# A change to a kernel

A Trainium2 kernel in raw Bass. Each change is traced through the code before it is run; then its result is given, and at the end why.

## The inputs

From the reference program:

~~~python
D_MODEL = 1024
BATCH = 1
SEQ = 256
DEPTH = 2
DEC_BATCH = 8
DEC_SEQ = 4
PAST_LEN = 256
PAGE_SIZE = 128
HEAD_DIM = 64
N_HEADS_A = D_MODEL // HEAD_DIM
MOBA_BLOCK = 256
MOBA_TOPK = 3
MOBA_QCHUNK = 128
DIL_GROUPS = ((128, 1), (512, 4), (2048, 16))
N_GROUPS_B = len(DIL_GROUPS)
N_HEADS_B = D_MODEL // (2 * HEAD_DIM)
W_MAX = max(w for w, _ in DIL_GROUPS)
ROT_DIM = HEAD_DIM // 4
ROPE_THETA = 500000.0
ATTN_SCALE = HEAD_DIM ** -0.5
D_FF = 2816
N_EXPERTS = 8
TOP_K = 2
D_FF_EXPERT = 3584
MOE_BLOCK = 128
N_A_LAYERS = DEPTH // 2
N_B_LAYERS = DEPTH - N_A_LAYERS
N_DENSE = (DEPTH + 1) // 2
N_MOE = DEPTH // 2
RMS_EPS = 1e-6
kernel_name = 'yoco_moba_dilated_moe_step'
~~~

The reference program's inputs, by name, type and shape:

~~~text
x_prompt: float32 [1, 256, 1024]
x_sample: float32 [8, 4, 1024]
cache_a_k: float32 [1, 20, 128, 16, 64]
cache_a_v: float32 [1, 20, 128, 16, 64]
cache_b_k: float32 [8, 256, 8, 64]
cache_b_v: float32 [8, 256, 8, 64]
page_table: int32 [8, 2]
norm_attn_a: float32 [1, 1024]
w_qkv_a: float32 [1, 1024, 3072]
qnorm_a: float32 [1, 64]
knorm_a: float32 [1, 64]
w_o_a: float32 [1, 1024, 1024]
norm_kv_b: float32 [1024]
w_kv_b: float32 [1024, 1024]
knorm_b: float32 [64]
norm_attn_b: float32 [1, 1024]
w_q_b: float32 [1, 1024, 1536]
qnorm_b: float32 [1, 64]
w_o_b: float32 [1, 512, 1024]
norm_ffn: float32 [2, 1024]
w_gu_dense: float32 [1, 1024, 5632]
w_down_dense: float32 [1, 2816, 1024]
w_router: float32 [1, 1024, 8]
w_gu_moe: float32 [1, 8, 1024, 7168]
w_down_moe: float32 [1, 8, 3584, 1024]
~~~

## The kernel

This version passes the check below. Parts that the changes do not touch are left out, as marked.

~~~python
import concourse.bass as bass
from concourse import mybir
from contextlib import ExitStack
F32 = mybir.dt.float32
F32R = mybir.dt.float32r
I32 = mybir.dt.int32
ALU = mybir.AluOpType
ACT = mybir.ActivationFunctionType
AXX = mybir.AxisListType.X
AXXY = mybir.AxisListType.XY
P = 128
D = 1024
KD = D // P
SEQ = 256
NSEQ, QLEN = 8, 4
NSAMP = NSEQ * QLEN
T = SEQ + NSAMP
PAST = 256
PAGE = 128
NPHYS = 20
DH = 64
HA, HB, GB = 16, 8, 3
# ... lines 23 to 30 left out
TB = [(0, P), (P, P), (2 * P, NSAMP)]
PIECE = 2048
RAW = 6
RING = 12
SPL = 3
QKV_P, WO_P, GU_P, DN_P, KV_P, QB_P, WOB_P = 12, 4, 22, 16, 4, 6, 2
PRE = QKV_P + WO_P + GU_P + DN_P + KV_P + QB_P + WOB_P
CAP, NG = 96, 3
HALF_W = (512, 384)
# ... lines 40 to 42 left out
PER = EXP_GU + EXP_DN
EXP_SIZE = [2048] * 16 + [1536] * 16 + [1024 * c for c in DN_CHUNKS]
EXP_AT = [sum(EXP_SIZE[:q]) for q in range(PER + 1)]
OVER = 5
CONST = {}
# ... lines 48 to 54 left out
NCONST = _at
# ... lines 56 to 69 left out
def build_program(nc, io):
    ctx = ExitStack()
    with ctx:
# ... lines 73 to 75 left out
        def sem(name):
            if name not in named:
                named[name] = ctx.enter_context(nc.semaphore(name))
            return named[name]
# ... lines 80 to 84 left out
        cst = sb("cst", [P, NCONST])
# ... lines 86 to 94 left out
        def con(name, rows=P):
# ... lines 96 to 142 left out
        KS, VS, RS = 4 * 4 * T, 4 * 1024, 4 * PIECE
        A = attention("a", HA, 1, MASK_A, dict(
# ... lines 145 to 147 left out
            vraw=[(False, 80000 + VS * i) for i in range(4)] + [(True, 4 * RS + VS * i) for i in range(4)]))
        B = attention("b", HB, GB, MASK_B, dict(
            q=0, k=13824, v=18432, pt=0, pvs=27648, p=49152, vT=62976, st=29696, qblk=78848, spt=85120, mask=86656, ps=4, units=UNITS_B,
            keys=[(True, 2 * RS + KS * i) for i in range(4)] + [(False, 30720 + KS * i) for i in range(4)],
            vraw=[(True, 2 * RS + 4 * KS + VS * i) for i in range(3)] + [(False, 67584 + VS * i) for i in range(2)]))
# ... lines 153 to 188 left out
        act = at("act", 36864, [P, NG, 32 * KE])
        pm4 = at("pm4", 47616, [P, 3, NG, P])
        pmt4 = at("pmt4", 52224, [P, NG, T])
        sg = at("sg", 58368, [P, NG, 512])
        xg = at("xg", 64512, [P, NG, 32 * KD])
        out_rows = at("out_rows", 70656, [P, NG, 256])
        htok = at("htok", 12288, [P, 3, D])
        mixed = [at("mixed0", 12288, [P, 3, D]), at("mixed1", 24576, [P, 3, D])]
        zeros = at("zeros", 92928, [P, NG, 256])
        am = at("am", 78848, [P, NG, 512])
        pm = at("pm", 86016, [P, 3, P])
        xgs = at("xgs", 89088, [P, D])
        out_toks = at("out_toks", 73728, [P, D])
        rw = sb("rw", [P, KD, NE])
# ... lines 203 to 209 stand in the diff
        gslot = at("gslot", 94944, [P, 3, NE])
        rowf = at("rowf", 93184, [P, 4, 3])
        rowi = at("rowi", 93312, [P, 4, 3], I32)
# ... lines 213 to 216 left out
        h_rows = nc.dram_tensor("h_rows", (NBLK + 1, CAP, D), F32, kind="Internal").ap()
        o_rows = nc.dram_tensor("o_rows", (NBLK + 1, CAP, D), F32, kind="Internal").ap()
        h_flat, o_flat = (x.rearrange("b s d -> (b s) d") for x in (h_rows, o_rows))
        def whole(rows, i):
            return rows[i].rearrange("s d -> (s d)").rearrange("(p n) -> p n", p=P)
        def block_rows(rows, n):
            return rows[bass.ds(n, 1)].rearrange("b s d -> (b s) d")
        T_E, T_H, T_N = 0, OVER + 1, 2 * OVER + 2
        pgt = sb("pgt", [1, 2 * NSEQ], I32)
        qs = sb("qs", [P, 2])
        psum = ctx.enter_context(nc.psum_tensor("psum", [P, 8, 512], F32))
        ps = [psum[:, i, :] for i in range(8)]
        def cols(w, lo, n):
            return w[:, lo:lo + n].rearrange("(k p) n -> p k n", p=P)
        W = []
        W += [cols(io["w_qkv_a"][0], 256 * i, 256) for i in range(QKV_P)]
        W += [cols(io["w_o_a"][0], 256 * i, 256) for i in range(WO_P)]
        for i in range(GU_P // 2):
            W += [cols(io["w_gu_dense"][0], o + 256 * i, 256) for o in (0, FF)]
        for i in range(DN_P):
            W += [cols(io["w_down_dense"][0][1408 * (i % 2):1408 * (i % 2 + 1), :], P * (i // 2), P)]
# ... lines 238 to 244 left out
        hi_ready, pieces_split, pieces_used = sem("hi_ready"), sem("pieces_split"), sem("pieces_used")
# ... lines 246 to 252 left out
        def split_hi(eng, p, size):
            eng.wait_ge(raw_loaded[p % RAW], 16 * (p // RAW + 1))
            if p >= SPL:
                eng.wait_ge(pieces_used, p - SPL + 1)
# ... lines 257 to 279 left out
        P_GU = P_WO + WO_P
# ... lines 281 to 285 left out
        tiles_b = (B["pieces"], 2, 38)
# ... lines 287 to 296 left out
        def gain(name, k):
            a, _ = CONST[name]
            return cst[:, a + k:a + k + 1]
# ... lines 300 to 306 stand in the diff
            loaded = sem(f"keys_loaded{z}")
            if n >= b["kring"]:
                eng.wait_ge(sem(f"scored_{tg}"), sample_scored(b, (n - b["kring"]) // 4))
            elif b["keys_after"][slot] is not None:
# ... lines 311 to 319 stand in the diff
            tg, nj = b["tag"], b["nj"]
            if z >= 1:
                eng.wait_ge(sem(f"scored_{tg}"), sample_scored(b, z - 1))
# ... lines 323 to 325 left out
        def query_block(eng, copy, b, gr):
            tg, nj, ng, groups = b["tag"], b["nj"], b["ng"], b["nj"] // 4
# ... lines 328 to 330 left out
            else:
                eng.wait_ge(sem(f"scored_{tg}"), sample_scored(b, groups - 1))
# ... lines 333 to 341 left out
        def _(eng):
            eng.dma_start(cst[:, G0:NCONST], io["const"][:, G0:NCONST]).then_inc(sem("gains_loaded"), 16)
            eng.dma_start(xT[:, 0:KD // 2, :], io["xT"][:, 0:KD // 2, :]).then_inc(sem("x_loaded"), 16)
            eng.dma_start(xT[:, KD // 2:KD, :], io["xT"][:, KD // 2:KD, :]).then_inc(sem("x_rest"), 16)
            eng.dma_start(cst[:, F0:F0 + P], io["const"][:, F0:F0 + P]).then_inc(sem("sum_loaded"), 16)
            for p in range(2):
                load_piece(eng, p, W[p])
            for lo, hi in ((0, F0), (F0 + P, G0)):
                eng.dma_start(cst[:, lo:hi], io["const"][:, lo:hi]).then_inc(sem("const_loaded"), 16)
            for p in range(2, RAW):
# ... lines 352 to 366 stand in the diff
            eng.wait_ge(sem("spv_done_a"), 2 * A["nj"])
            for p in range(P_WO + WO_P, PRE):
                load_piece(eng, p, W[p])
# ... lines 370 to 372 left out
            def expert_piece(e, q):
                lo, hi = P * EXP_AT[q], P * EXP_AT[q + 1]
                return io["w_moe"][bass.ds(e, 1), lo:hi].rearrange("e (p n) -> p e n", p=P)
            def expert_load(n, q, e):
                slot, size = q % RING, EXP_SIZE[q % PER]
                eng.dma_start(wexp[:, slot:slot + 1, 0:size], expert_piece(e, q % PER)).then_inc(exp_loaded[slot], 16)
# ... lines 379 to 381 left out
            for n in range(4):
                key_load(eng, B, n)
            eng.wait_ge(sem("normed_b"), B["nv"])
            for n in range(4, 2 * B["nj"]):
                key_load(eng, B, n)
            eng.wait_ge(sem("scored_b"), sample_scored(B, 0))
            eng.wait_ge(sem("spv_done_b"), 2 * B["nj"])
            for q in range(2, RING):
                if q < RAW:
                    eng.wait_ge(pieces_split, PRE - RAW + q + 1)
                else:
                    eng.wait_ge(pieces_used, PRE - SPL + (q - RAW) % SPL + 1 if q < RAW + SPL else PRE)
                expert_load(0, q, 0)
            def expert_loads(n, e, e_next, h_next, last=False):
                for q in range(RING, PER if last else PER + RING):
                    eng.wait_ge(pieces_used, PER * n + PRE + q - RING + 1)
                    expert_load(n, q, e if q < PER else e_next)
                    if q == RING + 2:
                        eng.wait_ge(sem("out_copied"), n + 1)
                        eng.dma_start(block_rows(o_rows, n), out_toks[0:CAP, :])\
# ... lines 402 to 408 stand in the diff
            for n in range(NE - 2):
                expert_loads(n, n, n + 1, n + 1)
            eng.wait_ge(sem("route_ready"), 3)
# ... lines 412 to 415 left out
            with eng.Else():
                with eng.Fori(0, OVER) as t:
                    e = entry(bass.ds(t + T_E, 1), NE - 1)
                    e_next = entry(bass.ds(t + T_E + 1, 1), NE - 1)
                    h_next = entry(bass.ds(t + T_H + 1, 1), NBLK - 1)
                    expert_loads(t + NE - 1, e, e_next, h_next)
                expert_loads(OVER + NE - 1, NE - 1, None, None, last=True)
            for i in range(6):
                c, half = i // 2, i % 2
                t0, w = TB[c]
                eng.wait_ge(sem("y_added"), i + 1)
                eng.dma_start(io["y"][t0:t0 + w, 512 * half:512 * half + 512], xtok[0:w, c, 512 * half:512 * half + 512])\
# ... lines 428 to 430 left out
        def _(eng):
            eng.dma_start(pgt[0:1, :], io["page_table"]).then_inc(sem("pages_loaded"), 16)
            eng.wait_ge(sem("x_loaded"), 16)
            for k in range(POOL_SQ):
                if k == KD // 2:
                    eng.wait_ge(sem("x_rest"), 16)
                nc.gpsimd.tensor_tensor(sq[:, k], xT[:, k], xT[:, k], ALU.mult).then_inc(sem("x_squared"), 1)
            eng.wait_ge(sem("pages_loaded"), 16)
            def cosine(b, r):
                eng.wait_ge(sem(f"gained_{b['tag']}"), r + 1)
                nc.gpsimd.tensor_tensor(b["dest"][r], b["gained"][r % 4], con("cos"), ALU.mult).then_inc(sem(f"waved_{b['tag']}"), 1)
            def sine(b, r):
                eng.wait_ge(sem(f"shuffled_{b['tag']}"), r + 1)
                nc.gpsimd.tensor_tensor(sq[:, 5 + r % 3], sq[:, 5 + r % 3], con("sin"), ALU.mult).then_inc(sem(f"waved_{b['tag']}"), 1)
            def store_keys(b, out):
                k0 = 8 if b is A else 0
                for half in range(2):
                    lo, hi = b["nj"] // 2 * half, b["nj"] // 2 * (half + 1)
                    eng.wait_ge(sem(f"finished_{b['tag']}"), k0 + hi)
                    eng.dma_start(out[P * lo:P * hi, :].rearrange("(j p) t -> p j t", p=P), b["kT"][:, lo:hi, :])\
# ... lines 451 to 453 left out
            def store_values(b, out):
                eng.wait_ge(sem(f"vtok_done_{b['tag']}"), b["nj"])
                eng.dma_start(out[0:SEQ, :].rearrange("(b p) n -> p b n", p=P), b["vtok"][:, 0:2, :]).then_inc(sem(f"v_stored_{b['tag']}"), 16)
                eng.dma_start(out[SEQ:T, :], b["vtok"][0:NSAMP, 2, :]).then_inc(sem(f"v_stored_{b['tag']}"), 16)
            def value_load(b, n):
                tg, slot = b["tag"], n % b["vring"]
                z, groups = n // 4, b["nj"] // 4
                seq, lo = 4 * (z // groups) + n % 4, 512 * (z % groups)
                loaded = sem(f"vraw_loaded{z}")
                if n >= b["vring"]:
                    eng.wait_ge(sem(f"spv_done_{tg}"), n - b["vring"] + 1)
                elif b["vraw_after"][slot] is not None:
# ... lines 466 to 480 stand in the diff
                value_load(A, n)
            store_keys(A, io["ak"])
            eng.wait_ge(sem("vtok_turned_a"), 4)
            clear_queries(A)
            for n in range(A["vring"], 2 * A["nj"]):
                value_load(A, n)
            store_values(A, io["av"])
# ... lines 488 to 495 left out
            eng.dma_start(rw[:, :, :], io["w_router"][0].rearrange("(k p) e -> p k e", p=P)).then_inc(sem("router_loaded"), 16)
# ... lines 497 to 507 left out
            eng.dma_start(B["mask"][:, :], io["mask_b"]).then_inc(sem("mask_loaded_b"), 16)
# ... lines 509 to 519 left out
            eng.wait_ge(pieces_split, B["pieces"] + (B["nrot"] + B["nv"]) // 2 + 2)
            new_keys(eng, nc.gpsimd.tensor_copy, B, 0)
            eng.wait_ge(sem("new_keys_b"), 1)
            eng.wait_ge(pieces_used, PRE - SPL + 1)
# ... lines 524 to 554 left out
            eng.wait_ge(sem("rows_ready"), 6)
            eng.wait_ge(sem("route_ready"), 2)
            for c in range(3):
                w = TB[c][1]
                for i in range(2):
                    nc.gpsimd.indirect_dma_start(h_flat, bass.IndirectOffsetOnAxis(ap=rowi[0:w, i, c:c + 1], axis=0),
                                                 htok[0:w, c, :], None).then_inc(sem("rows_moved"), 16)
            eng.wait_ge(sem("rows_moved"), 96)
            eng.wait_ge(sem("last_stored"), 16)
            for i in range(2):
                for c, (t0, w) in enumerate(TB):
                    nc.gpsimd.indirect_dma_start(mixed[i][0:w, c, :], None, o_flat,
                                                 bass.IndirectOffsetOnAxis(ap=rowi[0:w, 2 + i, c:c + 1], axis=0)).then_inc(sem("rows_moved"), 16)
            for b in "ab":
                eng.wait_ge(sem(f"k_stored_{b}"), 32)
                eng.wait_ge(sem(f"v_stored_{b}"), 32)
        @block.tensor
        def _(eng):
# ... lines 573 to 600 left out
            def project(b, tiles, sources):
                nrot, nt = b["nrot"], b["nrot"] + b["nv"]
# ... lines 603 to 658 left out
            def attend(b):
                tg, nj, ng = b["tag"], b["nj"], b["ng"]
                nt = b["nrot"] + b["nv"]
                out_bank = ps[b["s_bank"]]
                def bank_free(k, g):
                    u, ring = score_unit(b, k, g), len(b["score_banks"])
                    if u < ring:
                        bank = b["score_banks"][u]
                        if bank < 4:
                            eng.wait_ge(sem(f"normed_{tg}"), b["nv"] - 3 + (bank - nt) % 4)
# ... lines 669 to 732 left out
                def sample_values(k, z):
# ... lines 734 to 742 left out
                    for s in range(4):
                        n = 4 * z + s
                        slot = n % b["vring"]
# ... lines 746 to 786 left out
            def router(part):
                if part == 0:
                    eng.wait_ge(sem("router_scaled"), 1)
                eng.wait_ge(sem("added_wob"), 4 * part + 4)
# ... lines 791 to 794 left out
            def residual(p0, tiles, tag, b, early=False):
                kn, xh, xl, tg = b["nj"], b["ohi"], b["olo"], b["tag"]
                per, groups = tiles[1], kn // 4
                first = 4 * (groups - 1)
                for m in range(2) if early else range(KD):
# ... lines 800 to 806 left out
                    for k in range(first) if early else range(first if m < 2 else 0, kn):
                        if m == 0:
                            eng.wait_ge(sem(f"o_low_{tg}"), k + 1)
                            eng.wait_ge(sem(f"so_copied_{tg}"), groups + k // 4 + 1)
# ... lines 811 to 824 left out
            for k in range(KD):
                eng.wait_ge(sem("norm_lo_ready"), norm_count("norm_f", k))
                for t in range(4):
                    slot, c = (P_GU + t // 2) % SPL, (k * 2 + t % 2) * P
# ... lines 829 to 832 left out
            for i in range(1, GU_P // 2):
                for part in range(2):
# ... lines 835 to 840 left out
                    for s in range(2):
# ... lines 842 to 846 left out
                        ins.then_inc(tile_sem(tiles_gu, 4 * i + 2 * part + s), 1)
            for m in range(KD):
                for part in range(2):
# ... lines 850 to 862 left out
                    ins.then_inc(pieces_used, 1)
# ... lines 864 to 866 left out
            def turn_rows(i):
                half, c = i % 2, i // 2
                t0, w = TB[c]
                for u in range(4):
                    ins = nc.tensor.transpose(ps[ROW_BANK[i]][0:w, u * P:(u + 1) * P], xT[:, 4 * half + u, t0:t0 + w], con("ident"))
                ins.then_inc(sem("x_turned"), 1)
# ... lines 873 to 886 left out
            for c, (t0, w) in enumerate(TB):
                for d in range(c + 1):
                    wd = TB[d][1]
# ... lines 890 to 893 left out
            for d in range(3):
                wd = TB[d][1]
                ins = nc.tensor.matmul(ps[5][:, 0:8], con("ones", wd), sel[0:wd, 0, 8 * d:8 * d + 8], start=d == 0, stop=d == 2)
            ins.then_inc(sem("placed"), 1)
            def scatter():
                eng.wait_ge(sem("pmt_copied"), NG)
                eng.wait_ge(sem("last_copied"), 2)
                for c, (t0, w) in enumerate(TB):
                    if c == 2:
                        eng.wait_ge(sem("y_added"), 2)
                    for r in range(NG):
                        for j in range(4):
                            row = slice(32 * j, 32 * j + 32)
                            ins = nc.tensor.matmul(ps[j + 4 * (c % 2)][0:w, 0:256], pmt4[row, r, t0:t0 + w],
                                                   out_rows[row, r, :], start=r == 0, stop=r == NG - 1)
                    ins.then_inc(sem("scattered"), 1)
            def one_hot_turn(r):
                if r == 0:
                    eng.wait_ge(sem("one_hot"), 2)
                if r == 2:
                    eng.wait_ge(sem("pmt_copied"), 1)
# ... lines 915 to 943 stand in the diff
                for q in range(8, EXP_GU):
                    if q == 8:
                        eng.wait_ge(sem("x_rows"), 6)
                    if q == 16:
                        eng.wait_ge(sem("silu_done"), 6 * n + NG)
                    if q == 24:
                        eng.wait_ge(sem("gated_up"), 6 * n + NG)
                    gate_or_up(n, q)
# ... lines 952 to 958 left out
                for dq in range(EXP_DN):
                    q = EXP_GU + dq
                    take_expert(n, q)
                    if dq == 0:
                        eng.wait_ge(sem("act_ready"), 6 * n + NG)
                        eng.wait_ge(sem("out_copied"), n + 1)
                        if last:
                            eng.wait_ge(sem("pmt_copied"), NG)
                    for k in range(DN_CHUNKS[dq]):
                        if kk == 16:
                            eng.wait_ge(sem("act_ready"), 6 * n + 2 * NG)
                        for r in range(NG):
# ... lines 971 to 975 left out
                    ins.then_inc(pieces_used, 1)
            eng.wait_ge(sem("one_hot"), 1)
            eng.wait_ge(sem("rows_ready"), 6)
# ... lines 979 to 990 stand in the diff
                expert_begin(n + 1)
            eng.wait_ge(sem("route_ready"), 3)
            over = eng.value_load(tab[0:1, T_N:T_N + 1], min_val=0, max_val=OVER)
# ... lines 994 to 1003 left out
        def _(eng):
            eng.wait_ge(sem("gains_loaded"), 16)
            done = [0]
            def split_upto(p):
                while done[0] <= min(p, PRE - 1):
                    src = W[done[0]]
                    split_hi(eng, done[0], src.shape[1] * src.shape[2])
                    done[0] += 1
# ... lines 1012 to 1019 left out
            def project(b, tiles, gains):
                nrot, nt, tg = b["nrot"], b["nrot"] + b["nv"], b["tag"]
# ... lines 1022 to 1049 left out
            def attend(b):
# ... lines 1051 to 1064 left out
                        eng.wait_ge(sem(f"pt_turned_{tg}"), k - b["ps"] + 1)
# ... lines 1066 to 1087 left out
                def sample_high(z):
                    eng.wait_ge(sem("picked"), b["z0"] + z + 1)
                    t0, j0 = SEQ + 16 * (z // (nj // 4)), 4 * z % nj
# ... lines 1091 to 1186 left out
            split_upto(B["pieces"] + 2)
# ... lines 1188 to 1190 left out
            split_upto(PRE - 1)
# ... lines 1192 to 1198 left out
            def copy_row(i, scaled):
                half, c = i % 2, i // 2
                w = TB[c][1]
                rows = ps[ROW_BANK[i]][0:w, :]
                eng.wait_ge(sem("x_turned"), i + 1)
                if scaled:
                    nc.scalar.activation(htok[0:w, c, 512 * half:512 * half + 512], rows, ACT.Copy, scale=mst[0:w, c, 2:3]).then_inc(sem("rows_ready"), 1)
                else:
                    nc.scalar.activation(xtok[0:w, c, 512 * half:512 * half + 512], rows, ACT.Copy).then_inc(sem("x_rows"), 1)
            copy_row(0, False)
            copy_row(1, False)
            eng.wait_ge(sem("mst_ready"), 1)
            eng.wait_ge(sem("rows_summed"), 1)
# ... lines 1212 to 1217 stand in the diff
                copy_row(i, False)
            def out_copy(i, tag):
                r0, nr = 2 * i, 2 - i
                nc.scalar.activation(out_rows[:, r0:r0 + nr, :].rearrange("p r d -> p (r d)"), ps[6 + i][:, 0:256 * nr], ACT.Copy)\
                    .then_inc(sem(tag), 1)
            def expert(n, last=False):
                def silu(half, r):
                    wd = HALF_W[half]
                    eng.wait_ge(pieces_used, PER * n + PRE + 16 * half + 8)
# ... lines 1227 to 1230 left out
                eng.wait_ge(pieces_used, PER * n + PRE)
                eng.wait_ge(sem("out_stored"), 16 * n + 16)
                for r in range(NG):
# ... lines 1234 to 1238 left out
                for r in range(NG):
                    silu(0, r)
                if last:
                    for r in range(NG):
                        eng.wait_ge(sem("one_hot_turned"), r + 1)
                        nc.scalar.activation(pmt4[:, r, :], ps[(6, 7, 6)[r]][:, 0:T], ACT.Copy).then_inc(sem("pmt_copied"), 1)
                for r in range(NG):
# ... lines 1246 to 1252 stand in the diff
            over = eng.value_load(tab[0:1, T_N:T_N + 1], min_val=0, max_val=OVER)
            def finish(last):
                expert(last, last=True)
                eng.wait_ge(pieces_used, PER * last + PER + PRE)
# ... lines 1257 to 1266 left out
        def _(eng):
# ... lines 1268 to 1270 left out
            def split_upto(p):
                while done[0] <= min(p, PRE - 1):
                    src = W[done[0]]
                    split_lo(eng, done[0], src.shape[1] * src.shape[2])
                    done[0] += 1
# ... lines 1276 to 1291 left out
            def project(b, tiles):
                nrot, nt, tg = b["nrot"], b["nrot"] + b["nv"], b["tag"]
                for m in range(nt + 3):
# ... lines 1295 to 1298 left out
                    if nrot <= m < nt:
                        eng.wait_ge(tile_sem(tiles, m), tile_count(tiles, m))
                        V.tensor_tensor(b["vT"][:, m - nrot], ps[m % 4][:, 0:T], b["rs"][:, 0], ALU.mult).then_inc(sem(f"normed_{tg}"), 1)
# ... lines 1302 to 1317 left out
                    if 0 <= m - 7 < nrot:
                        r = m - 7
                        eng.wait_ge(sem(f"spread_{tg}"), r + 1)
                        eng.wait_ge(sem(f"rotated_{tg}"), r + 1)
# ... lines 1322 to 1329 stand in the diff
                eng.wait_ge(sem(f"mask_loaded_{tg}"), 16)
                def masked_max(k, u):
                    st = b["st"][:, u % 4]
                    if ng > 1 and k >= b["ps"]:
                        eng.wait_ge(sem(f"pt_turned_{tg}"), k - b["ps"] + 1)
                    for g in range(ng):
                        eng.wait_ge(sem(f"scored_{tg}"), score_unit(b, k, g) + 1)
                        for i, (lo, hi) in enumerate(((0, P), (P, 384))):
                            at_ = ps[score_bank(b, k, g)][:, lo:hi]
                            out = at_ if ng == 1 else b["p"][:, k % b["ps"], g, lo:hi]
                            ins = V.tensor_tensor_reduce(out=out, in0=at_, in1=b["mask"][:, 384 * g + lo:384 * g + hi], scale=1.0,
# ... lines 1341 to 1344 left out
                def probabilities(k, u):
# ... lines 1346 to 1353 left out
                    V.tensor_scalar(p[:, 0, 0:P], p[:, 0, 0:P], st[:, 16:17], None, ALU.mult)
                    V.tensor_scalar(p[:, 0, P:384], p[:, 0, P:384], st[:, 17:18], None, ALU.mult).then_inc(sem(f"probs_{tg}"), 1)
# ... lines 1356 to 1366 left out
                            eng.wait_ge(sem(f"pt_turned_{tg}"), k - b["ps"] + 1)
# ... lines 1368 to 1379 left out
                def sample_low(z):
                    eng.wait_ge(sem("so_high"), b["z0"] + z + 1)
                    t0, j0 = SEQ + 16 * (z // groups), 4 * z % nj
# ... lines 1383 to 1405 left out
                if b is A:
                    query_block(eng, V.tensor_copy, b, 0)
                    eng.wait_ge(pieces_split, b["pieces"] + (b["nrot"] + b["nv"]) // 2 + 2)
                    new_keys(eng, V.tensor_copy, b, 0)
                for t in range(len(b["units"]) + 5):
# ... lines 1411 to 1424 left out
                    else:
# ... lines 1426 to 1429 left out
                        for k in now[1:2]:
                            max_job(k)
                        if low[0] == P_:
# ... lines 1433 to 1439 stand in the diff
            V.tensor_scalar(qs[:, 0:1], gain("qn_a", 0), SCALE, None, ALU.mult)
            V.tensor_scalar(qs[:, 1:2], gain("qn_b", 0), SCALE, None, ALU.mult).then_inc(sem("q_gains"), 1)
            eng.wait_ge(sem("x_loaded"), 16)
# ... lines 1443 to 1446 left out
            split_upto(1)
# ... lines 1448 to 1450 left out
            for m in range(KD):
                eng.wait_ge(tile_sem(tiles_wo, m), tile_count(tiles_wo, m))
                add_tile(m, "wo")
                if m % 2 == 0:
                    if m > 0:
                        norm_lo("norm_f", "g_ffn0", m - 1, hh, hl)
                    split_upto(P_WO + m // 2 + 2)
                    norm_lo("norm_f", "g_ffn0", m, hh, hl)
            norm_lo("norm_f", "g_ffn0", KD - 1, hh, hl)
            split_upto(P_GU + 2)
            norm_factor("norm_f", rs)
            for i in range(GU_P // 2 + 1):
                if i < GU_P // 2:
                    split_upto(P_GU + 2 * i + 2)
                    for s in range(2):
# ... lines 1466 to 1469 left out
                        V.tensor_tensor(gate_s[:, t % 4], ps[4 * ((i + 1) % 2) + s][:, 0:T], rs[:, 0], ALU.mult).then_inc(sem("gate_normed"), 1)
                    split_upto(P_GU + 2 * i + 3)
                    for s in range(2):
# ... lines 1473 to 1476 left out
                        V.tensor_tensor(gate_u[:, t % 4], ps[4 * ((i + 1) % 2) + 2 + s][:, 0:T], rs[:, 0], ALU.mult).then_inc(sem("up_normed"), 1)
                        eng.wait_ge(sem("silued"), t + 1)
                        eng.wait_ge(sem("up_normed"), t + 1)
                        V.tensor_tensor(gate_u[:, t % 4], gate_s[:, t % 4], gate_u[:, t % 4], ALU.mult).then_inc(sem("gated"), 1)
# ... lines 1481 to 1485 left out
            for m in range(KD):
                split_upto(P_DN + 2 * m + 3)
                eng.wait_ge(pieces_used, P_DN + 2 * m + 2)
# ... lines 1489 to 1498 left out
            V.tensor_tensor(rwg[:, :, 0:NE], rw[:, :, :], cst[:, g1:g1 + KD].unsqueeze(2).to_broadcast([P, KD, NE]), ALU.mult).then_inc(sem("router_scaled"), 1)
# ... lines 1500 to 1540 left out
            def one_hot_last():
                for c, (t0, w) in enumerate(TB):
                    for r in range(NG):
                        ins = V.tensor_scalar(pm4[0:w, c, r, :].rearrange("p (j s) -> p j s", j=4),
                                              con("slots", w)[:, 32 * r:32 * r + 32].unsqueeze(1).to_broadcast([w, 4, 32]),
                                              pslot[0:w, c, NE - 1:NE], None, ALU.is_equal)
                ins.then_inc(sem("one_hot"), 1)
            def add_mixed(j, c):
                w = TB[c][1]
                ins = V.scalar_tensor_tensor(out=xtok[0:w, c, :], in0=mixed[j][0:w, c, :], scalar=mst[0:w, c, 6 + j:7 + j], in1=xtok[0:w, c, :],
                                             op0=ALU.mult, op1=ALU.add)
                if c == 2:
                    chain(ins)
            def add_rows(i):
                c, half = i // 2, i % 2
                w = TB[c][1]
# ... lines 1557 to 1561 left out
                V.scalar_tensor_tensor(out=y, in0=src, scalar=gslot[0:w, c, NE - 1:NE], in1=y, op0=ALU.mult, op1=ALU.add)\
# ... lines 1563 to 1565 left out
            V.tensor_tensor(mst[:, :, 3], mst[:, :, 3], mst[:, :, 2], ALU.mult).then_inc(sem("mst_ready"), 1)
            ov = lambda i: ovf[:, i, :]
            ovb = CONST["over"][0]
            ov_e, ov_b = cst[:, ovb:ovb + 16], cst[:, ovb + 16:ovb + 32]
            cnt = ps[5][:, 0:8].unsqueeze(2).to_broadcast([P, NE, 2])
# ... lines 1571 to 1583 stand in the diff
            j0 = CONST["slots"][0]
            eng.wait_ge(sem("route_ready"), 1)
            chain(V.tensor_tensor_scan(ov(2), ov(1), ov(0), 0.0, ALU.mult, ALU.add))
            starts = ov(2).rearrange("p (e b) -> p e b", b=2)[:, :, 0]
            V.scalar_tensor_tensor(out=ovf[:, 3, 0:NE], in0=starts, scalar=float(CAP), in1=con("extra"), op0=ALU.mult, op1=ALU.add)
            V.tensor_tensor(s3(10), pslot[:, :, :], con("row0").rearrange("p (c e) -> p c e", e=NE), ALU.add)
            chain(V.tensor_scalar(s3(8), pslot[:, :, :], CAP + 0.5, None, ALU.is_gt))
            chain(V.tensor_tensor(s3(8), s3(8), ovf[:, 3, 0:NE].unsqueeze(1).to_broadcast([P, 3, NE]), ALU.mult))
            chain(V.tensor_tensor(s3(10), s3(10), s3(8), ALU.add))
            V.tensor_tensor(s3(8), s3(4), s3(10), ALU.mult)
            chain(V.tensor_tensor(s3(9), s3(5), s3(10), ALU.mult))
            V.tensor_reduce(rowf[:, 0, :], s3(8), AXX, ALU.add)
            chain(V.tensor_reduce(rowf[:, 1, :], s3(9), AXX, ALU.add))
            chain(V.tensor_scalar(rowf[:, 2:4, :], rowf[:, 0:2, :], float(CAP), None, ALU.add))
            V.tensor_copy(rowi.rearrange("p k c -> p (k c)"), rowf.rearrange("p k c -> p (k c)")).then_inc(sem("route_ready"), 1)
            chain(V.tensor_reduce(tabf[:, T_N:T_N + 1], ov(0), AXX, ALU.max))
            V.tensor_scalar(tabf[:, T_N:T_N + 1], tabf[:, T_N:T_N + 1], float(OVER), None, ALU.mult)
            chain(V.tensor_tensor(fours(0), four(ov(2)), cst[:, j0:j0 + OVER].unsqueeze(2).to_broadcast([P, OVER, 16]), ALU.is_equal))
            chain(V.tensor_tensor(fours(0), fours(0), four(ov(0)), ALU.mult))
            chain(V.tensor_reduce(ovf[:, 4, 0:OVER], fours(0), AXX, ALU.add))
            chain(V.tensor_tensor(fours(80), fours(0), four(ov_e), ALU.mult))
# ... lines 1605 to 1607 left out
            chain(V.scalar_tensor_tensor(out=ovf[:, 6, 0:OVER], in0=cst[:, j0:j0 + OVER], scalar=-(OVER + 1.0), in1=ovf[:, 4, 0:OVER],
                                         op0=ALU.add, op1=ALU.mult))
# ... lines 1610 to 1618 left out
            def expert(n, first=False, last=False):
                def turn(half, r):
                    wd, k0 = HALF_W[half], 16 * half
                    eng.wait_ge(sem("gated_up"), 6 * n + NG * half + r + 1)
                    V.transpose(act[:, r, 32 * k0:32 * k0 + wd], am[:, r, 0:wd]).then_inc(sem("act_ready"), 1)
                def gate_up(half, r):
                    wd = HALF_W[half]
                    eng.wait_ge(sem("silu_done"), 6 * n + NG * half + r + 1)
                    eng.wait_ge(pieces_used, PER * n + PRE + 16 * half + 16)
                    if half == 1 or not first:
                        eng.wait_ge(sem("act_ready"), 6 * n + NG * half)
                    V.tensor_tensor(am[:, r, 0:wd], sg[:, r, 0:wd], ps[NG + r][:, 0:wd], ALU.mult).then_inc(sem("gated_up"), 1)
                if last:
                    one_hot_last()
                for half in range(2):
                    if half == 1 and last:
                        eng.wait_ge(sem("rows_moved"), 192)
                        eng.wait_ge(sem("x_rows"), 6)
# ... lines 1637 to 1639 left out
                    for r in range(NG):
                        gate_up(half, r)
                    for r in range(NG):
                        turn(half, r)
                if not last:
                    eng.wait_ge(pieces_used, PER * n + PRE + EXP_GU)
                    eng.wait_ge(sem("xg_loaded"), 16 * n + 16)
# ... lines 1647 to 1656 stand in the diff
            over = eng.value_load(tab[0:1, T_N:T_N + 1], min_val=0, max_val=OVER)
            before_last = steps[0]
            with eng.If(over == 0):
# ... lines 1660 to 1669 left out
def constants():
    import numpy as np
    c = np.zeros((P, NCONST), np.float32)
    def put(name, a):
        lo, hi = CONST[name]
        c[:, lo:hi] = a
# ... lines 1676 to 1704 left out
def masks():
# ... lines 1706 to 1722 left out
    for g, (win, dil) in enumerate(((128, 1), (512, 4), (2048, 16))):
        ok = lambda q, k: (k <= q) & (q - k <= win) & ((q - k) % dil == 0)
        mb[:, 384 * g:384 * (g + 1)] = prompt(ok)
        for gr in range(2):
            lo = 384 * GB + T * (GB * gr + g)
            mb[:, lo:lo + T] = np.concatenate(sample(ok, gr), axis=1)
    return tuple(np.where(m, 0.0, NEG).astype(np.float32) for m in (ma, mb))
# ... lines 1730 to 1740 left out
def kernel(x_prompt, x_sample, cache_a_k, cache_a_v, cache_b_k, cache_b_v, page_table,
# ... lines 1742 to 1750 left out
    for name, v in (("g_attn_a", norm_attn_a), ("g_ffn0", norm_ffn[0]), ("g_kv", norm_kv_b), ("g_attn_b", norm_attn_b),
                    ("g_ffn1", norm_ffn[1])):
        lo, hi = CONST[name]
        const[:, lo:hi] = np.asarray(v).reshape(KD, P).T
    lo, hi = CONST["g_slots"]
    const[:, lo:hi] = np.asarray(norm_ffn[1]).reshape(4, KD, 32).transpose(0, 2, 1).reshape(P, KD)
    for name, v in (("qn_a", qnorm_a), ("kn_a", knorm_a), ("qn_b", qnorm_b), ("kn_b", knorm_b)):
        lo, hi = CONST[name]
        const[:, lo] = np.tile(np.asarray(v).reshape(DH), 2)
    mask_a, mask_b = masks()
    arrays = dict(
        xT=np.ascontiguousarray(x.reshape(T, KD, P).transpose(2, 1, 0)), const=const, mask_a=mask_a, mask_b=mask_b,
        cache_a_k=np.asarray(cache_a_k).reshape(NPHYS, 4, 32, 2, 4, P).transpose(3, 0, 5, 1, 4, 2).reshape(2, NPHYS, P, 4 * PAGE), cache_a_v=np.asarray(cache_a_v).reshape(1, NPHYS, PAGE, HA * DH),
# ... lines 1764 to 1768 left out
    io = {k[3:]: nc.dram_tensor(k, v.shape, mybir.dt.from_np(v.dtype), kind="ExternalInput").ap() for k, v in arrays.items()}
    for name, shape in (("y", (T, D)), ("ak", (HA * DH, T)), ("av", (T, HA * DH)), ("bk", (HB * DH, T)), ("bv", (T, HB * DH))):
        io[name] = nc.dram_tensor(f"out_{name}", shape, F32, kind="ExternalOutput").ap()
# ... lines 1772 to 1780 left out
~~~

## The check

Each version is built for the chip and then run in the instruction-level simulator with its race detector on. The run must end, and the outputs must be finite and agree with the reference within bounds. A version can fail by a data race, a semaphore race, a deadlock, NaN or inf, wrong values, a read of memory that it has not written, or a refusal by the build. The simulator fills memory that was never written with NaN and refuses most reads of bytes that still belong to an earlier tile. The race detector takes semaphore waits and drains, with what follows from them, as order. Queue order serves between TensorE's matmuls and transposes, except in the row-tile case below; on another engine it does not order a compute instruction's write after an earlier compute instruction's read, whatever the distance. It also counts as data races, when nothing orders them, two engines on one PSUM bank and 32-partition quadrant, reads included; two matmuls from different row tiles of one tiling mode into one bank and quadrant; and two Pool instructions in which different Q7 cores both read or both write the same 16 partitions, the cores being counted from each operand's start partition. A wait on an engine's compute instruction covers its earlier compute instructions. Most reads of SBUF or PSUM bytes last written under another tensor's name are refused, padding included.

## Change 1, to the kernel above

~~~diff
--- before.py
+++ after.py
@@ -203,7 +203,7 @@
         rwg = at("rwg", 96256, [P, KD, 32])
         ovw = at("ovw", 96256, [P, 256])
         lg = rt[:, 1, :]
-        FIRST_BANKS = (7, 5)
+        FIRST_BANKS = (7, 5, 6)
         ROW_BANK = (0, 1, 2, 3, 4, 6)
         sel = at("sel", 93696, [P, 12, 3 * NE])
         pslot = at("pslot", 94848, [P, 3, NE])
@@ -300,7 +300,9 @@
         def last_piece(b, i):
             end = b["pieces"] + (b["nrot"] + b["nv"]) // 2 + 2
             return max(p for p in range(end) if p % RAW == i)
-        def key_load(eng, b, n):
+        def page_number(eng, i):
+            return eng.value_load(pgt[0:1, i:i + 1], min_val=0, max_val=NPHYS - 1)
+        def key_load(eng, b, n, pages=None):
             tg, slot = b["tag"], n % b["kring"]
             z, groups = n // 4, b["nj"] // 4
             seq, lo = 4 * (z // groups) + n % 4, 512 * (z % groups)
@@ -311,9 +313,8 @@
                 eng.wait_ge(pieces_split, last_piece(b, b["keys_after"][slot]) + 1)
             if b is A:
                 for j in range(2):
-                    pg = eng.value_load(pgt[0:1, 2 * seq + j:2 * seq + j + 1], min_val=0, max_val=NPHYS - 1)
                     eng.dma_start(b["keys"][slot][:, 4 * j:4 * j + 4].rearrange("p b c n -> p (b c n)"),
-                                  io["cache_a_k"][z % groups][bass.ds(pg, 1)].rearrange("a p n -> p (a n)")).then_inc(loaded, 16)
+                                  io["cache_a_k"][z % groups][bass.ds(pages[2 * seq + j], 1)].rearrange("a p n -> p (a n)")).then_inc(loaded, 16)
             else:
                 eng.dma_start(b["keys"][slot][:, 0:8].rearrange("p b c n -> p (b c n)"), io["cache_b_k"][seq]).then_inc(loaded, 32)
         def new_keys(eng, copy, b, z):
@@ -352,15 +353,16 @@
                 load_piece(eng, p, W[p])
             eng.dma_start(A["mask"][:, :], io["mask_a"]).then_inc(sem("mask_loaded_a"), 16)
             eng.wait_ge(sem("pages_loaded"), 16)
+            pages = [page_number(eng, i) for i in range(2 * NSEQ)]
             for n in range(2):
-                key_load(eng, A, n)
+                key_load(eng, A, n, pages)
             for p in range(RAW, P_WO + 2):
                 load_piece(eng, p, W[p])
             for n in range(2, 8):
-                key_load(eng, A, n)
+                key_load(eng, A, n, pages)
             eng.wait_ge(sem("normed_a"), A["nv"])
             for n in range(8, 2 * A["nj"]):
-                key_load(eng, A, n)
+                key_load(eng, A, n, pages)
             eng.wait_ge(sem("scored_a"), sample_scored(A, A["nj"] // 2 - 1))
             for p in range(P_WO + 2, P_WO + WO_P):
                 load_piece(eng, p, W[p])
@@ -402,7 +404,7 @@
                             .then_inc(sem("last_stored" if last else "out_stored"), 16)
                     if q == 20 and not last:
                         eng.wait_ge(sem("rows_moved"), 96)
-                        eng.wait_ge(sem("xg_ready"), 2 * n + 2)
+                        eng.wait_ge(sem("xg_ready"), NG * (n + 1))
                         eng.dma_start(xgs[:, :], h_flat[bass.ds(h_next * CAP, P), :]).then_inc(sem("xg_loaded"), 16)
             def entry(at, most):
                 return eng.value_load(tab[0:1, at], min_val=0, max_val=most)
@@ -466,15 +468,16 @@
                     eng.wait_ge(pieces_split, last_piece(b, b["vraw_after"][slot]) + 1)
                 if b is A:
                     for j in range(2):
-                        pg = eng.value_load(pgt[0:1, 2 * seq + j:2 * seq + j + 1], min_val=0, max_val=NPHYS - 1)
-                        eng.dma_start(b["vraw"][slot][:, j, :], io["cache_a_v"][0][bass.ds(pg, 1), :, lo:lo + 512]
+                        eng.dma_start(b["vraw"][slot][:, j, :], io["cache_a_v"][0][bass.ds(pages[2 * seq + j], 1), :, lo:lo + 512]
                                       .rearrange("a p n -> p (a n)")).then_inc(loaded, 16)
                 else:
                     eng.dma_start(b["vraw"][slot], io["cache_b_v"][seq].rearrange("(j p) n -> p j n", p=P)).then_inc(loaded, 32)
             eng.wait_ge(sem("const_loaded"), 32)
+            pages = []
             for r in range(A["nrot"]):
                 cosine(A, r)
                 sine(A, r)
+                pages.append(page_number(eng, r))
                 if 8 <= r < 12:
                     value_load(A, r - 8)
             for n in range(4, A["vring"]):
@@ -915,29 +918,27 @@
                 for c, (t0, w) in enumerate(TB):
                     ins = nc.tensor.transpose(ps[(6, 7, 6)[r]][:, t0:t0 + w], pm4[0:w, c, r, :], con("ident", w)[:, 0:w])
                 ins.then_inc(sem("one_hot_turned"), 1)
-            def gather(part):
-                for k in range(4):
-                    out = ps[FIRST_BANKS[part]][:, 0:4 * CAP].rearrange("p (r k s) -> p k r s", r=NG, k=4)[:, k]
-                    for c, (t0, w) in enumerate(TB):
-                        for j in range(4):
-                            lo = 256 * j + 32 * (4 * part + k)
-                            ins = nc.tensor.matmul(out[32 * j:32 * j + 32], htok[0:w, c, lo:lo + 32],
-                                                   pm[0:w, c, 0:CAP].rearrange("p (r s) -> p r s", r=NG), start=c == 0, stop=c == 2)
+            def gather(r):
+                for c, (t0, w) in enumerate(TB):
+                    for j in range(4):
+                        ins = nc.tensor.matmul(ps[FIRST_BANKS[r]][32 * j:32 * j + 32, 0:256], pm[0:w, c, 32 * r:32 * r + 32],
+                                               htok[0:w, c, 256 * j:256 * j + 256], start=c == 0, stop=c == 2)
                 ins.then_inc(sem("rows_gathered"), 1)
             def take_expert(n, q):
                 before = PRE // RAW if q % RING < RAW else 0
                 eng.wait_ge(exp_loaded[q % RING], 16 * (PER // RING) * n + 16 * (before + q // RING + 1))
-            def gate_or_up(n, q):
+            def gate_or_up(n, q, groups=range(NG)):
                 half, part, k = q // 16, q // 8 % 2, q % 8
                 wd = HALF_W[half]
                 take_expert(n, q)
-                for r in range(NG):
+                for r in groups:
                     for j in range(4):
                         ins = nc.tensor.matmul(ps[NG * part + r][32 * j:32 * j + 32, 0:wd], xg[:, r, 32 * k:32 * k + 32],
                                                wexp[:, q % RING, wd * j:wd * j + wd], start=k == 0, stop=k == KD - 1)
-                ins.then_inc(pieces_used, 1)
+                if NG - 1 in groups:
+                    ins.then_inc(pieces_used, 1)
             def expert_begin(n):
-                eng.wait_ge(sem("xg_ready"), 2 * n + 2)
+                eng.wait_ge(sem("xg_ready"), NG * (n + 1))
                 for q in range(8):
                     gate_or_up(n, q)
             def expert(n, last=False):
@@ -979,12 +980,16 @@
             gather(0)
             eng.wait_ge(sem("route_ready"), 1)
             gather(1)
-            eng.wait_ge(sem("x_rows"), 3)
-            eng.wait_ge(sem("xg_ready"), 1)
-            for q in range(4):
-                gate_or_up(0, q)
-            eng.wait_ge(sem("xg_ready"), 2)
-            for q in range(4, 8):
+            eng.wait_ge(sem("x_rows"), 6)
+            gather(2)
+            for r in range(2):
+                eng.wait_ge(sem("xg_ready"), r + 1)
+                for q in range(2):
+                    gate_or_up(0, q, (r,))
+            eng.wait_ge(sem("xg_ready"), NG)
+            for q in range(2):
+                gate_or_up(0, q, (2,))
+            for q in range(2, 8):
                 gate_or_up(0, q)
             for n in range(NE - 1):
                 expert(n)
@@ -1212,6 +1217,7 @@
             nc.scalar.activation(mst[:, 0:2, 1], ps[5][:, 0:2], ACT.Sqrt, bias=eps, scale=1.0 / D)
             nc.scalar.activation(mst[0:NSAMP, 2, 1:2], ps[5][0:NSAMP, 2:3], ACT.Sqrt, bias=con("eps", NSAMP), scale=1.0 / D).then_inc(sem("column_ready"), 1)
             eng.wait_ge(sem("row_factor"), 1)
+            eng.wait_ge(sem("v_stored_b"), 32)
             for i in range(6):
                 copy_row(i, True)
             for i in range(2, 6):
@@ -1246,7 +1252,7 @@
                     silu(1, r)
             eng.wait_ge(sem("mst_ready"), 2)
             nc.scalar.activation(mst[:, :, 4], mst[:, :, 3], ACT.Exp).then_inc(sem("column_ready"), 1)
-            eng.wait_ge(sem("xg_ready"), 2)
+            eng.wait_ge(sem("xg_ready"), NG)
             for n in range(NE - 1):
                 expert(n)
             eng.wait_ge(sem("route_ready"), 3)
@@ -1322,8 +1328,10 @@
                         V.tensor_tensor(b["dest"][r], b["dest"][r], ps[(5, 7)[r % 2]][:, 0:T], ALU.mult).then_inc(sem(f"finished_{tg}"), 1)
                     if m == 3:
                         head_floor("norm_" + tg, b["rs"])
-                    if m < nt and m % 2 == 0:
+                    if m < nt and m % 2 == 0 and (b is A or m < nt - 2):
                         split_upto(b["pieces"] + m // 2 + 2)
+                    if b is B and m == nt - 3:
+                        split_upto(b["pieces"] + nt // 2 + 1)
             def attend(b):
                 tg, nj, ng = b["tag"], b["nj"], b["ng"]
                 groups = nj // 4
@@ -1433,7 +1441,8 @@
                             prompt_low(low[1])
                         if kind4 == S_:
                             sample_low(i4)
-                eng.wait_ge(sem(f"v_stored_{tg}"), 32)
+                if b is A:
+                    eng.wait_ge(sem("v_stored_a"), 32)
             def add_tile(m, tag):
                 V.tensor_tensor(xT[:, m], xT[:, m], ps[m % 4][:, 0:T], ALU.add).then_inc(sem(f"added_{tag}"), 1)
                 eng.wait_ge(sem(f"added_{tag}"), m + 1)
@@ -1571,13 +1580,14 @@
             eng.wait_ge(sem("placed"), 2)
             V.tensor_tensor(ov(0).rearrange("p (e b) -> p e b", b=2), cnt, ov_b.rearrange("p (e b) -> p e b", b=2), ALU.is_gt).then_inc(sem("route_ready"), 1)
             gs = CONST["g_slots"][0]
-            def gains(k0, nk):
-                return cst[:, gs + k0:gs + k0 + nk].unsqueeze(1).unsqueeze(3).to_broadcast([P, NG, nk, 32])
-            for part in range(2):
-                eng.wait_ge(sem("rows_gathered"), part + 1)
-                V.tensor_tensor(xg[:, :, 128 * part:128 * part + 128].rearrange("p r (k s) -> p r k s", k=4),
-                                ps[FIRST_BANKS[part]][:, 0:4 * CAP].rearrange("p (r k s) -> p r k s", r=NG, k=4), gains(4 * part, 4), ALU.mult)\
-                    .then_inc(sem("xg_ready"), 1)
+            def times_gains(r):
+                rows = xg[:, r, :].rearrange("p (k s) -> p k s", k=KD)
+                V.tensor_tensor(rows, rows, cst[:, gs:gs + KD].unsqueeze(2).to_broadcast([P, KD, 32]), ALU.mult).then_inc(sem("xg_ready"), 1)
+            for r in range(NG):
+                eng.wait_ge(sem("rows_gathered"), r + 1)
+                V.transpose(xg[:, r, :], ps[FIRST_BANKS[r]][:, 0:256]).then_inc(sem("xg_turned"), 1)
+                eng.wait_ge(sem("xg_turned"), r + 1)
+                times_gains(r)
             def fours(lo):
                 return ovw[:, lo:lo + 16 * OVER].rearrange("p (j x) -> p j x", j=OVER)
             four = lambda a: a.unsqueeze(1).to_broadcast([P, OVER, 16])
@@ -1647,10 +1657,10 @@
                     for r in range(NG):
                         for j in range(4):
                             ins = V.transpose(xg[32 * j:32 * j + 32, r, :], xgs[32 * r:32 * r + 32, 256 * j:256 * j + 256])
-                    ins.then_inc(sem("xg_ready"), 1)
-                    eng.wait_ge(sem("xg_ready"), 2 * n + 3)
-                    rows = xg[:, :, :].rearrange("p r (k s) -> p r k s", k=KD)
-                    V.tensor_tensor(rows, rows, gains(0, KD), ALU.mult).then_inc(sem("xg_ready"), 1)
+                        ins.then_inc(sem("xg_turned"), 1)
+                    for r in range(NG):
+                        eng.wait_ge(sem("xg_turned"), NG * n + NG + r + 1)
+                        times_gains(r)
             for n in range(NE - 1):
                 expert(n, first=n == 0)
             eng.wait_ge(sem("route_ready"), 3)
~~~

### Trace

1. Hunks in order.
- `FIRST_BANKS` gains bank 6.
- `page_number` is split out; `key_load` takes `pages`, and SP loads 16 page values once.
- The SP `q == 20` wait becomes `xg_ready >= NG * (n + 1)`.
- The Pool queue builds `pages` in the `A["nrot"]` loop, and its `value_load` indexes it.
- `gather(r)` swaps operands and writes 256 columns of banks 7, 5, 6. `gate_or_up` takes `groups`, and `expert_begin` waits on a new count.
- The PE opening sequence has three gathers, an `x_rows` 6 wait and per-group gate matmuls.
- ScalarE waits `v_stored_b` 32 before the scaled rows, and `xg_ready` NG.
- VectorE's last low split in `project(B)` moves; its `v_stored` wait stays for A only.
- VectorE does transpose plus `times_gains`, with new semaphore `xg_turned`, at the start and in `expert`.

2. Page values. On SP, `pages` has 2*8 = 16 entries, loaded after `pages_loaded` 16. `key_load(A, 15)`: z = 3, groups = 2, seq = 4*1+3 = 7, entries 14 and 15. `key_load(B, n)` passes None, but the B branch never indexes it. Is Pool's list long enough at its first use? A has 8 q tiles and 8 k tiles, so nrot = 16. At r = 8 nine entries exist and n = 0 uses 0 and 1; at r = 11 n = 3 uses 6 and 7; after the loop there are 16. The closure reads `pages` only after `pages = []`. Registers: the old code made two loads per call, 32 over sixteen calls; the new one makes 16, but holds them live. No printed line gives a register limit.

3. Gather layout. For r, c, j: stationary `pm[0:w, c, 32r:32r+32]` (K = w, M = 32), moving `htok[0:w, c, 256j:256j+256]`, output partitions 32j..32j+31, 256 fp32 = 1 KiB of one bank. So partition 32j+s, column 32k+a holds feature 256j+32k+a of slot s in group r. `V.transpose` works in 32x32 blocks, as the Trainium skill's VectorE page says, giving xg partition 32j+a, column 32k+s. The old gather put feature `256 * j + 32 * (4 * part + k)` + a on partition 32j+a, with columns (k, s). The layouts are equal.

4. Accumulation with c outer and j inner: does `start` at c = 0 for one j wipe another j? The skill's PSUM page says clearing is per bank and quadrant, and each j owns one quadrant. The four open groups are therefore independent. For c = 2, K = 32 against 128 before it, but that is another tiling mode rather than another row tile of the same mode.

5. Gains. `g_slots` is laid out [j, a, k], so `cst[p, gs+k]` is the gain of feature 256j+32k+a. `times_gains` views xg[:, r] as (k s) and broadcasts over s. Values match the old product. The in-place read follows `eng.wait_ge(sem("xg_turned"), r + 1)`.

6. Banks at the opening. Bank 7 is outside `ROW_BANK`, and `gather(0)` follows `one_hot` 1 as before. Bank 5: `cnt` is read by the instruction that increments `route_ready`, and `gather(1)` waits `route_ready` 1. Bank 6 holds row turn i = 5, which ScalarE reads twice, the last time in `copy_row(5, False)`. x_rows counts 2 + 4 = 6, so `x_rows >= 6` covers both reads before `gather(2)`. Gate groups 0..2 of part 0 write banks 0, 1, 2, also freed by `x_rows` 6. VectorE meanwhile transposes banks 7, 5, 6, so there is no shared bank. Parts with q >= 8 use banks 3, 4, 5; PE has passed `xg_ready` NG by then, so the bank 5 transpose is done.

7. Opening order. r = 0: q = 0 (`start`), q = 1; r = 1 likewise after `xg_ready` 2; then after 3, r = 2 for q = 0, 1; then q = 2..7 for all. Each bank sees k = 0..7 in order. `pieces_used` is incremented only when 2 is in `groups`: once for each q, by the last reader of that slot. The total stays 8. Could this deadlock? `gather(2)` needs ScalarE rows, which need `row_factor`, `x_turned` and the stored values; none of them wait on xg.

8. Counters in `expert(n)`. `xg_turned` starts at 3; for n = 0 it goes to 4, 5, 6, and the waits are 3*0+3+r+1 = 4, 5, 6. For n = 6: 22, 23, 24. The increment rides the fourth j, and a wait covers earlier transposes. `xg_ready` is 3 then 6; `expert_begin(1)` waits 6. SP at n = 1 waits 6 before overwriting `xgs`, which was read by the transposes that precede it. Could a transpose of expert n overtake PE's reads or the previous `times_gains`? `pieces_used >= PER * n + PRE + EXP_GU` comes after PE's gate and up matmuls, which themselves waited on that `xg_ready`; both are ordered.

9. The moved `v_stored_b` wait. B's `v=18432`, taken as vtok, [P, 3, 512] fp32, spans 18432..24576; `htok` spans 12288..24576. The only printed first writers of `htok` are scaled `copy_row`s, now behind the wait on the same engine. `copy_row(0/1, False)` run earlier but write `xtok`, which is live beside `htok` and so cannot overlap it. `mixed0` overwrites 12288..24576 later, after `rows_ready`. Does the store get issued without help from ScalarE's later work? VectorE needed it earlier still, at the end of `attend(B)`, so yes. VectorE's printed writes after `attend(B)` lie elsewhere, among them xT, sel 93696 and xg 64512..67584. Some placements (`rt`, `mst`) are left out.

10. xg overlaps B's vT (62976..67584). Its PE readers precede `vtok_done_b`, then the stores, then ScalarE's wait, `rows_ready`, the gather and VectorE's write. That chain still holds through `rows_gathered`.

11. The low split in `project(B)`. B has 10 pieces before w_o, so nt = 20 and PRE = pieces + 12. Old: m = 16 reaches pieces+10, m = 18 reaches pieces+11. New: m = 16 still gives +10; m = 17 gives +11; m = 18 does nothing. Piece +11 reuses the slot of +8, tiles 16 and 17. VectorE at m = 17 has already waited for tile 17, so `pieces_used` does not block. Its hi half comes from ScalarE; the printed `split_upto(PRE - 1)` there follows left-out lines, as does the body of its `project`. Could ScalarE need VectorE's m = 18 work before producing it? The printed lines neither show nor exclude that: a remaining risk, not a finding.

12. Operands. VectorE transpose reads fp32 PSUM into SBUF and `times_gains` has SBUF inputs, both starting at partition 0. Matmul operands are the same tensors with roles swapped. `gains` in VectorE has no printed user left.

13. Weighing. No printed line shows a fault. The riskiest new access is `gather(2)` on bank 6, closed by `eng.wait_ge(sem("x_rows"), 6)`; next is the `htok` write over vtok, closed by ScalarE's `v_stored_b` wait. The earlier split of the last piece leaves some chance of a hang. The forecast is a pass.

Verdict before the run: it passes the check (chance of passing: 77 in 100).

### Result

The version passed the check. It also gave the right result on a Trainium2 chip.

## Why change 1 passed

A near version failed with a data race:

~~~text
RaceCondition: Single-core race (core 0)
WRITE(htok_114) without proper synchronization with prior op READ(vtok_b_90) that updates v_stored_b to 16, but this WRITE only waited on v_stored_b >= 0. The prior op is SDMA packets on SWDGE queue 0 (qPoolDynamic) engines 0,1,2,3,4,5,6,7,8,9,10,11,12,13,14,15 (#68 on engine 0).
Prior Instruction I-2662 :  PL DMACopy wait:S[vtok_done_b]>=4 out=[dt.float32@out_bv_set:[[512, 128], [65536, 2], [1, 512]]] in=[dt.float32@vtok_b_90_set:[[1536, 128], [512, 2], [1, 512]]] queue=qPoolDynamic mode=Copy oob_is_err=True cce_op=AluOpType.bypass single_packet=False ant_dge_precooked=False  update:S[v_stored_b]+=16
[cut]
~~~

From that version to this one:

~~~diff
--- before.py
+++ after.py
@@ -1218,4 +1218,5 @@
             nc.scalar.activation(mst[0:NSAMP, 2, 1:2], ps[5][0:NSAMP, 2:3], ACT.Sqrt, bias=con("eps", NSAMP), scale=1.0 / D).then_inc(sem("column_ready"), 1)
             eng.wait_ge(sem("row_factor"), 1)
+            eng.wait_ge(sem("v_stored_b"), 32)
             for i in range(6):
                 copy_row(i, True)
~~~

The easiest place to break is the reuse of bytes between B's value rows and `htok`. `vtok` of B starts at `v=18432` and holds 3 × 512 fp32 per partition, so it spans 18432..24576. `htok` spans 12288..24576. The Pool queue's two stores of `vtok` each add 16 to `v_stored_b`.

VectorE's wait at the end of `attend` now covers A only, through `eng.wait_ge(sem("v_stored_a"), 32)`. ScalarE writes `htok` in `copy_row(i, True)`, so a wait on the stores has to come before these writes, on ScalarE or on an engine whose signal ScalarE waits for. `eng.wait_ge(sem("v_stored_b"), 32)`, placed just before that loop, does so.

The near version differs by that line alone. Its message names a WRITE of `htok_114` against the READ of `vtok_b_90` by I-2662, a store in the form of the two-block one, where the write "only waited on v_stored_b >= 0". The printed part of the message does not give the writing instruction. It is likely the scaled copy i = 3, whose bytes begin at 12288 + 4096 + 2048 = 18432.

The rule comes from the message and the DMA skill page: a DMA's source bytes may be overwritten after a wait on its full completion count, here 32 for two stores.

The trace in hindsight. The forecast was right. Step 9 decided it: it set out the overlap 18432..24576 inside 12288..24576 and closed it with ScalarE's wait, the very line that the near version lacks. Step 13 ranked bank 6 above it, while the near run shows the `htok` write as the failure one line away; both closures hold.

One sentence of step 6 is false: "Parts with q >= 8 use banks 3, 4, 5" holds for q = 8..15 and 24..31, but q = 16..23 have `part` 0 in `gate_or_up` and write banks 0, 1, 2. The step's conclusion stands, since bank 5 is reached only with `part` 1, after `xg_ready` NG. 

The pass settles for the simulator the open doubts of step 2 (live page registers), step 9 (placements of `rt` and `mst`) and step 11 (the earlier split of the last piece, which rested on left-out split code). The correct chip result adds one run on hardware.

To carry over. When a change removes or narrows a wait on a store's completion, list every later writer of the stored buffer's bytes, those under other names too, and check that each is still ordered after all the stores, for instance by its engine's wait, itself or through another engine's signal, for their full count.
